# Final down-projection and post-FFN norm: last token block split into two column halves, with its sum of squares, gain and residual reworked

A Trainium2 kernel in raw Bass, reviewed for correctness before it was run.

## The reference

~~~python
import math
import jax, jax.numpy as jnp
from jax import lax
import numpy as np
D_MODEL = 1024
BATCH = 1
SEQ = 512
DEPTH = 1
CHUNK = 64
Q_BLOCK = 128
HEAD_DIM = 64
N_HEADS_SPARSE = 8
N_HEADS_SB = 8
W_SPARSE = N_HEADS_SPARSE * HEAD_DIM
W_SB = N_HEADS_SB * HEAD_DIM
N_IDX_HEADS = 8
IDX_DIM = 64
INDEX_TOPK = 256
N_BUCKETS = 32
MAX_DISTANCE = 128
D_FF = -(-8 * D_MODEL // (3 * 256)) * 256
RMS_EPS = 1e-6
IN_SIZES = (W_SPARSE, W_SPARSE, W_SPARSE,
            N_IDX_HEADS * IDX_DIM, IDX_DIM, N_IDX_HEADS,
            W_SB, W_SB, W_SB,
            D_MODEL, D_MODEL)
IN_WIDTH = sum(IN_SIZES)
kernel_name = 'hybrid_dsa_stickbreaking_block'
def rmsnorm(x, g):
    xf = x.astype(jnp.float32)
    y = xf * lax.rsqrt(jnp.mean(xf * xf, axis=-1, keepdims=True) + RMS_EPS) * g.astype(jnp.float32)
    return y.astype(x.dtype)
def split_columns(p):
    offs = np.cumsum(np.array(IN_SIZES))[:-1].tolist()
    return jnp.split(p, offs, axis=-1)
def t5_bucket(rel):
    nb = N_BUCKETS // 2
    max_exact = nb // 2
    ret = (rel > 0).astype(jnp.int32) * nb
    n = jnp.abs(rel)
    nf = jnp.maximum(n, 1).astype(jnp.float32)
    large = max_exact + (jnp.log(nf / max_exact) / math.log(MAX_DISTANCE / max_exact)
                         * (nb - max_exact)).astype(jnp.int32)
    large = jnp.minimum(large, nb - 1)
    return ret + jnp.where(n < max_exact, n, large)
def sparse_attention(q, k, v, q_idx, k_idx, w_idx, rel_bias):
    B, S, H, dh = q.shape
    top_k = min(INDEX_TOPK, S // 4)
    spos = jnp.arange(S)
    k_idx_f = k_idx.astype(jnp.float32)
    def block(blk):
        t0 = blk * Q_BLOCK
        tpos = t0 + jnp.arange(Q_BLOCK)
        qi = lax.dynamic_slice_in_dim(q_idx, t0, Q_BLOCK, axis=1).astype(jnp.float32)
        wi = lax.dynamic_slice_in_dim(w_idx, t0, Q_BLOCK, axis=1).astype(jnp.float32)
        dots = jax.nn.relu(jnp.einsum('bqhd,bsd->bqhs', qi, k_idx_f) * IDX_DIM ** -0.5)
        score = jnp.einsum('bqhs,bqh->bqs', dots, wi * N_IDX_HEADS ** -0.5)
        admissible = (spos[None, :] // CHUNK) <= (tpos[:, None] // CHUNK)
        score = jnp.where(admissible[None], score, -jnp.inf)
        top_val, top_idx = lax.top_k(score, top_k)
        valid = jnp.isfinite(top_val)
        k_sel = jax.vmap(lambda kb, ib: kb[ib])(k, top_idx).astype(jnp.float32)
        v_sel = jax.vmap(lambda vb, ib: vb[ib])(v, top_idx).astype(jnp.float32)
        qa = lax.dynamic_slice_in_dim(q, t0, Q_BLOCK, axis=1).astype(jnp.float32)
        logits = jnp.einsum('bqhd,bqkhd->bhqk', qa, k_sel) * dh ** -0.5
        rel = top_idx - tpos[None, :, None]
        bias = rel_bias.astype(jnp.float32)[t5_bucket(rel)]
        logits = logits + bias.transpose(0, 3, 1, 2)
        logits = jnp.where(valid[:, None], logits, -jnp.inf)
        p = jax.nn.softmax(logits, axis=-1)
        return jnp.einsum('bhqk,bqkhd->bqhd', p, v_sel).astype(q.dtype)
    o = lax.map(block, jnp.arange(S // Q_BLOCK))
    return o.transpose(1, 0, 2, 3, 4).reshape(B, S, H * dh)
def stick_breaking_attention(q, k, v):
    B, S, H, dh = q.shape
    spos = jnp.arange(S)
    kf = k.astype(jnp.float32)
    vf = v.astype(jnp.float32)
    def block(blk):
        t0 = blk * Q_BLOCK
        tpos = t0 + jnp.arange(Q_BLOCK)
        qb = lax.dynamic_slice_in_dim(q, t0, Q_BLOCK, axis=1).astype(jnp.float32)
        z = jnp.einsum('bqhd,bshd->bhqs', qb, kf) * dh ** -0.5
        causal = (spos[None, :] < tpos[:, None])[None, None]
        log_beta = jax.nn.log_sigmoid(z)
        log_keep = jnp.where(causal, log_beta - z, 0.0)
        between = lax.cumsum(log_keep, axis=3, reverse=True) - log_keep
        a = jnp.where(causal, jnp.exp(log_beta + between), 0.0)
        return jnp.einsum('bhqs,bshd->bqhd', a, vf).astype(q.dtype)
    o = lax.map(block, jnp.arange(S // Q_BLOCK))
    return o.transpose(1, 0, 2, 3, 4).reshape(B, S, H * dh)
def setup_inputs(seed: int = 0) -> dict:
    key = jax.random.key(seed)
    ks = jax.random.split(key, 16)
    f32 = jnp.float32
    def w(k, shape, fan_in):
        return jax.random.normal(k, shape, f32) * fan_in ** -0.5
    def gain(k):
        return 1.0 + 0.05 * jax.random.normal(k, (DEPTH, D_MODEL), f32)
    return {
        'x': jax.random.normal(ks[0], (BATCH, SEQ, D_MODEL), f32),
        'w_in': w(ks[1], (DEPTH, D_MODEL, IN_WIDTH), D_MODEL),
        'w_branch_sparse': w(ks[2], (DEPTH, W_SPARSE, D_MODEL), W_SPARSE),
        'w_branch_sb': w(ks[3], (DEPTH, W_SB, D_MODEL), W_SB),
        'w_out': w(ks[4], (DEPTH, D_MODEL, D_MODEL), D_MODEL),
        'w_gate_up': w(ks[5], (DEPTH, D_MODEL, 2 * D_FF), D_MODEL),
        'w_down': w(ks[6], (DEPTH, D_FF, D_MODEL), D_FF),
        'g_pre_mix': gain(ks[7]),
        'g_post_mix': gain(ks[8]),
        'g_pre_ffn': gain(ks[9]),
        'g_post_ffn': gain(ks[10]),
        'rel_bias': 0.5 * jax.random.normal(ks[11], (N_BUCKETS, N_HEADS_SPARSE), f32),
    }
def reference(x, w_in, w_branch_sparse, w_branch_sb, w_out, w_gate_up, w_down,
              g_pre_mix, g_post_mix, g_pre_ffn, g_post_ffn, rel_bias):
    B, S, _ = x.shape
    for l in range(DEPTH):
        h = rmsnorm(x, g_pre_mix[l])
        proj = h @ w_in[l]
        (qa, ka, va, qi, ki, wi, qb, kb, vb, gate_a, gate_b) = split_columns(proj)
        o_a = sparse_attention(
            qa.reshape(B, S, N_HEADS_SPARSE, HEAD_DIM),
            ka.reshape(B, S, N_HEADS_SPARSE, HEAD_DIM),
            va.reshape(B, S, N_HEADS_SPARSE, HEAD_DIM),
            qi.reshape(B, S, N_IDX_HEADS, IDX_DIM), ki, wi, rel_bias)
        o_b = stick_breaking_attention(
            qb.reshape(B, S, N_HEADS_SB, HEAD_DIM),
            kb.reshape(B, S, N_HEADS_SB, HEAD_DIM),
            vb.reshape(B, S, N_HEADS_SB, HEAD_DIM))
        m = (jax.nn.sigmoid(gate_a) * (o_a @ w_branch_sparse[l])
             + jax.nn.sigmoid(gate_b) * (o_b @ w_branch_sb[l]))
        x = x + rmsnorm(m @ w_out[l], g_post_mix[l])
        h = rmsnorm(x, g_pre_ffn[l])
        g, u = jnp.split(h @ w_gate_up[l], 2, axis=-1)
        x = x + rmsnorm((jax.nn.silu(g) * u) @ w_down[l], g_post_ffn[l])
    return x
_drawn_inputs = setup_inputs
def setup_inputs(seed=0):
    import zlib
    import numpy as np
    out = dict(_drawn_inputs(seed))
    spreads = {}
    factors = {}
    for name, (base, spread) in spreads.items():
        noise = np.random.default_rng([zlib.crc32(name.encode()), seed]).standard_normal(out[name].shape)
        drawn = base * np.exp(spread * noise) if base else spread * noise
        out[name] = __import__('jax').numpy.asarray(drawn.astype(out[name].dtype))
    for name, factor in factors.items():
        out[name] = (out[name] * factor).astype(out[name].dtype)
    return out
~~~

## The kernel before

This version passed the check below.

Parts that the change does not touch are left out, as marked.

~~~python
import math
from contextlib import ExitStack
import numpy as np
import concourse.bass as bass
from concourse import mybir
F32 = mybir.dt.float32
F32R = mybir.dt.float32r
ACT = mybir.ActivationFunctionType
ALU = mybir.AluOpType
P = 128
D, S = 1024, 512
KC = D // P
TB = S // P
HD = 64
HEADS = 8
PAIRS = HEADS // 2
CHUNK = 64
TOPK = min(256, S // 4)
FF = -(-8 * D // (3 * 256)) * 256
FC = FF // P
EPS = 1e-6
BUCKETS, MAX_DISTANCE = 32, 128
W = HEADS * HD
COL_QA, COL_KA, COL_VA, COL_QI = 0, W, 2 * W, 3 * W
COL_KI = 4 * W
COL_QB = COL_KI + HD + HEADS
COL_KB, COL_VB = COL_QB + W, COL_QB + 2 * W
COL_GA = COL_QB + 3 * W
COL_GB = COL_GA + D
KW = HD + HEADS
T_QI = 0
T_QKB = T_QI + PAIRS
T_V = T_QKB + 2 * PAIRS
T_QKA = T_V + KC
T_GA = T_QKA + 2 * PAIRS
T_GB = T_GA + KC
T_BR = T_GB + KC
T_OUT = T_BR + KC
T_UP = T_OUT + KC
T_DOWN = T_UP + 2 * FC
T_END = T_DOWN + FC
PACK = {4: 0, 3: 512, 1: 896, 2: 1024}
TRI = 1280
ALL = 2 * HEADS
FILL = T_BR - T_QKA
LAST = 4
REPLACED = -3.4e38
OUTSIDE = -3.0e38
MASKED = -1.0e30
FIRST_FILL = 16
STEPS = (4, 6, 1)
def fill_range(i, part):
    first = FIRST_FILL + i * sum(STEPS) + sum(STEPS[:part])
    return first, first + STEPS[part]
def tiles_ended(first, end):
    return [k for k in range(FILL) if first < (k + 1) * KC <= end]
def t5_bucket(rel):
# ... lines 58 to 74 left out
def build(nc, x, w_in, w_branch_sparse, w_branch_sb, w_out, w_gate_up, w_down,
          g_pre_mix, g_post_mix, g_pre_ffn, g_post_ffn, rel_bias, out):
    ctx = ExitStack()
    def sem(name):
        return ctx.enter_context(nc.semaphore(name))
    top = [0]
    def sb(name, cols, dt=F32, rows=P):
        shape = [rows] + (list(cols) if isinstance(cols, (list, tuple)) else [cols])
        t = nc.alloc_sbuf_tensor_at(name, shape, dt, offset=base + top[0])
        top[0] += -(-int(np.prod(shape[1:])) * 4 // 32) * 32
        return t
    base = -(-nc.sbuf_base // 512) * 512
    h_hi, h_lo = sb("h_hi", [KC, S], F32R), sb("h_lo", [KC, S], F32R)
    raw = sb("raw", [4, 1024])
    w_hi, w_lo = sb("w_hi", [2, 1024], F32R), sb("w_lo", [2, 1024], F32R)
    ident = sb("ident", P)
    big_ident = sb("big_ident", P, F32R)
    neg_tri = sb("neg_tri", [2, P], F32R)
    rel_in_rows = sb("rel_in_rows", HEADS, rows=BUCKETS)
    sumsq, var, std, rstd = (sb(n, 4 * TB) for n in ("sumsq", "var", "std", "rstd"))
    max8 = sb("max8", [3, 8])
    w_tok = sb("w_tok", [TB, HEADS])
    far = sb("far", HEADS)
    row_max, neg_max, p_sum, p_inv = (sb(n, [2, TB]) for n in ("row_max", "neg_max", "p_sum", "p_inv"))
    rel_t = sb("rel_t", BUCKETS, rows=HEADS)
    top[0] = zone1 = -(-top[0] // 512) * 512
    proj = sb("proj", [16, S])
    v_tok = sb("v_tok", [TB, 1024])
    o_hi, o_lo = sb("o_hi", [KC, S], F32R), sb("o_lo", [KC, S], F32R)
    score = sb("score", TRI)
    zone2 = top[0]
    e_buf = sb("e_buf", [2, TRI])
    keep_buf, ends = sb("keep_buf", TRI), sb("ends", TRI)
    a_hi, a_lo = sb("a_hi", TRI, F32R), sb("a_lo", TRI, F32R)
    q_twice, k_both = sb("q_twice", [2, S], F32R), sb("k_both", [2, S], F32R)
    q_lo = sb("q_lo", [2, S], F32R)
    v_hi, v_lo = sb("v_hi", [TB, P], F32R), sb("v_lo", [TB, P], F32R)
    bias_mask = sb("bias_mask", TRI)
# ... lines 113 to 147 left out
    ps = ctx.enter_context(nc.psum_tensor("ps", [P, 8, 512], F32))
    flat = ps[:, :, :].rearrange("p b n -> p (b n)")
    def bank(b, cols=512):
        return ps[:, b, 0:cols]
    Z = [2 * 512, 5 * 512]
    def z(s, a, b):
        return flat[:, Z[s] + a:Z[s] + b]
    f_dram = nc.dram_tensor("f_dram", (HEADS, 384), F32, kind="Internal").ap()
    f_copies = nc.dram_tensor("f_copies", (HEADS, P, 384), F32, kind="Internal").ap()
    def sems(*names):
        return [sem(n) for n in names]
    x_in_got, x1_in = sems(*(f"x_in_got{t}" for t in range(TB))), sems(*(f"x1_in{t}" for t in range(TB)))
    small_in, first_in, kw_in, far_in = sems("small_in", "first_in", "kw_in", "far_in")
    g_mix_in, g_ffn_in, g_out_in, wsb_in = sems("g_mix_in", "g_ffn_in", "g_out_in", "wsb_in")
    f_out, stored, toep_in = sem("f_out"), sem("stored"), sems("toep_in0", "toep_in1")
    raw_in, w_hi_done, w_lo_done, tile_done = sems("raw_in", "w_hi_done", "w_lo_done", "tile_done")
    acc_free, wo_lo_done = sems("acc_free", "wo_lo_done")
    squared, var_done, root_done, inverse_done = (
        sems(*(f"{n}{k}" for k in range(4))) for n in ("squared", "var_done", "root_done", "inverse_done"))
    x_normed, block_turned, h_hi_done, h_lo_done = sems("x_normed", "block_turned", "h_hi_done", "h_lo_done")
    block_done, y_normed, x1_done = sems("block_done", "y_normed", "x1_done")
    y_done = sems("y_done0", "y_done1")
    const, const_gp, const_ve, tri_in = sems("const", "const_gp", "const_ve", "tri_in")
    small_turned, small_kept, gain_spread = sems("small_turned", "small_kept", "gain_spread")
    kw_hi_done, kw_lo_done, kw_done, wi_done, w_tok_done = sems("kw_hi_done", "kw_lo_done", "kw_done", "wi_done", "w_tok_done")
    ki_hi_done, ki_halves_done, qi_hi_done, qi_lo_zeroed = sems("ki_hi_done", "ki_halves_done", "qi_hi_done", "qi_lo_zeroed")
    idx_scores, idx_relu, idx_summed = sems("idx_scores", "idx_relu", "idx_summed")
    round_max, round_replaced, mask_done = sems("round_max", "round_replaced", "mask_done")
    passed = sem("passed")
    v_done, va_kept, vb_kept = sems("v_done", "va_kept", "vb_kept")
    qk_hi_done, q_lo_done, qk_halves_done = sems("qk_hi_done", "q_lo_done", "qk_halves_done")
    v_hi_done, v_lo_done, scores_done = sems("v_hi_done", "v_lo_done", "scores_done")
    out_done, o_hi_done, o_lo_done = sems("out_done", "o_hi_done", "o_lo_done")
    ends_done, keep_done, beta_done, scan_done = sems("ends_done", "keep_done", "beta_done", "scan_done")
    a_hi_done, a_lo_done = sems("a_hi_done", "a_lo_done")
    bias_mask_done, logits_done, neg_max_done, exp_done = sems("bias_mask_done", "logits_done", "neg_max_done", "exp_done")
    p_inv_done, probs_done, probs_turned = sems("p_inv_done", "probs_done", "probs_turned")
    sigmoid_done, gated, mixed, summed = sems("sigmoid_done", "gated", "mixed", "summed")
    m_hi_done, m_lo_done = sems("m_hi_done", "m_lo_done")
    silu_done, act_done, d_hi_done, d_lo_done = sems("silu_done", "act_done", "d_hi_done", "d_lo_done")
# ... lines 188 to 197 left out
    def _(sp):
        sp.dma_start(rel_in_rows[:, :], rel_bias).then_inc(small_in, 16)
        sp.dma_start(g_in[:, :], g_pre_mix).then_inc(small_in, 16)
        for t in range(2):
            sp.dma_start(x_in[:, t, :], x_rows[:, t, :]).then_inc(x_in_got[t], 16)
        def pair(d, j, src, first=None):
            if not isinstance(d, int) or d >= 2:
                sp.wait_ge(w_lo_done, (d - 1) * 2)
# ... lines 206 to 209 left out
            for u in range(2):
                dst, s = src(raw[:, at((d % 2) * 2 + u), :], j, u)
                sp.dma_start(dst, s).then_inc(raw_in, 16)
        def cols(w, first, step_j, step_u):
            def src(dst, j, u):
                return dst.rearrange("p o (c n) -> p (o c) n", c=KC), w[:, :, at(first + j * step_j + u * step_u, P)]
# ... lines 216 to 265 left out
        for j in range(KC // 2):
            pair(T_BR // 2 + j, j, branch, branch_sb)
            if j == 2:
                sp.wait_ge(tile_done, T_BR + 1)
                for t in range(TB):
                    sp.dma_start(x1[:, t, :], x_rows[:, t, :]).then_inc(x1_in[t], 16)
            if j == 0:
                toeplitz_rows(HEADS - 1)
        def rows(w):
            def src(dst, j, u):
                return dst.rearrange("p o n -> p (o n)"), w[at((2 * j + u) * P, P), :]
            return src
        loop(T_OUT, KC // 2, rows(w_out[0]))
        sp.wait_ge(m_lo_done, KC)
        sp.dma_start(g_mix_row[:, :], g_post_mix[0:1, :].partition_broadcast(P)).then_inc(g_mix_in, 16)
        sp.dma_start(g_ffn_row[:, :], g_pre_ffn[0:1, :].partition_broadcast(P)).then_inc(g_ffn_in, 16)
        for j in range(2):
            sp.wait_ge(wo_lo_done, 2 * j + 2)
            pair(T_UP // 2 + j, j, cols(wup, 0, P, FF))
        sp.dma_start(g_out_row[:, :], g_post_ffn[0:1, :].partition_broadcast(P)).then_inc(g_out_in, 16)
        with sp.Fori(2, FC) as j:
            pair(j + T_UP // 2, j, cols(wup, 0, P, FF))
        loop(T_DOWN, FC // 2, rows(w_down[0]))
        for t in range(TB - 1):
            sp.wait_ge(y_done[t // 2], t % 2 + 1)
            sp.dma_start(out_rows[:, t, :], x1[:, t, :]).then_inc(stored, 16)
        for n in range(2):
            sp.wait_ge(y_done[n], 3 - n)
            half = slice(n * 512, (n + 1) * 512)
            sp.dma_start(out_rows[:, TB - 1, half], x1[:, TB - 1, half]).then_inc(stored, 16)
        sp.wait_ge(stored, 16 * (TB + 1))
    @block.tensor
    def _(pe):
        mm = nc.tensor.matmul
        def weights(t):
            pe.wait_ge(w_hi_done, t + 1)
            pe.wait_ge(w_lo_done, t + 1)
        def chunk_mms(acc, slot, c, first, last, a_hi_, a_lo_, hi=w_hi, lo=w_lo):
            whi_c = hi[:, slot, c * P:(c + 1) * P]
            wlo_c = lo[:, slot, c * P:(c + 1) * P]
            mm(acc, whi_c, a_hi_, start=first, stop=False)
            mm(acc, whi_c, a_lo_, start=False, stop=False)
            return mm(acc, wlo_c, a_hi_, start=False, stop=last)
        def proj_part(acc, slot, c0, c1):
            for c in range(c0, c1):
                ins = chunk_mms(acc, slot, c, c == 0, c == KC - 1, h_hi[:, c, :], h_lo[:, c, :])
# ... lines 312 to 318 left out
        def proj_tile(t, e, slot, acc):
            weights(t)
            if not isinstance(e, int) or e >= 2:
                pe.wait_ge(acc_free, e - 1)
            proj_part(acc, slot, 0, KC).then_inc(tile_done, 1)
        def token_block(t, slot, act_hi_, act_lo_, first, last, hi=w_hi, lo=w_lo):
            for p, (a, w) in enumerate(((act_hi_, hi), (act_hi_, lo), (act_lo_, hi))):
                for n in range(2):
                    ins = mm(bank(2 * t + n), a[:, t * P:(t + 1) * P], w[:, slot, n * 512:(n + 1) * 512],
                             start=first and p == 0, stop=last and p == 2)
            return ins
        def token_tile(slot, act_hi_, act_lo_, first, last, order=range(TB), before=None, signal=None,
                       hi=w_hi, lo=w_lo):
            for i, t in enumerate(order):
                if before:
                    before(i)
                ins = token_block(t, slot, act_hi_, act_lo_, first, last, hi, lo)
                if signal is not None and i < TB - 1:
                    ins.then_inc(signal, 1)
            return ins
        def block_by_block(end, hi, lo, acts, ready, before=None, lead=LAST):
            steps = [(t, i) for part in ((0, lead), (lead, LAST)) for t in range(2) for i in range(*part)]
            for t, i in steps + [(t, i) for t in range(2, TB) for i in range(LAST)]:
                if t == 0:
                    weights(end - LAST + i)
                    ready(i)
                if before:
                    before(t, i)
                ins = token_block(t, i, *acts[i], False, i == LAST - 1, hi, lo)
                if t == TB - 1:
                    ins.then_inc(tile_done, 1)
                elif i == LAST - 1:
                    ins.then_inc(block_done, 1)
        def turn(k, t, src):
            pe.wait_ge(x_normed, k * TB + t + 1)
            for c in range(KC):
                ins = nc.tensor.transpose(bank(2 * t + c // 4)[:, c % 4 * P:(c % 4 + 1) * P],
                                          src[:, t, c * P:(c + 1) * P], ident[:, :])
            ins.then_inc(block_turned, 1)
        def first_part(k, tile, u, t0, t1):
            if t0 == 0:
# ... lines 360 to 362 left out
            if t1 == TB:
                ins.then_inc(tile_done, 1)
        pe.wait_ge(const, 2)
        pe.wait_ge(small_in, 32)
# ... lines 367 to 408 left out
        for u in range(2):
            for half in range(2):
# ... lines 411 to 416 left out
                ins = proj_part(bank(u), u, 4 * half, 4 * half + 4)
            ins.then_inc(tile_done, 1)
        with pe.Fori(1, PAIRS) as j:
            for u in range(2):
# ... lines 421 to 425 left out
        for c in range(KC):
            weights(T_V + c)
            ins = token_tile(c % 2, h_hi[:, c, :], h_lo[:, c, :], c == 0, c == KC - 1,
                             order=(1, 2, 3, 0) if c == 0 else range(TB), before=v_banks if c == 0 else None,
                             signal=v_done if c == KC - 1 else None)
            ins.then_inc(tile_done, 1)
        def fill(first, end):
            for s in range(first, end):
                k, c = s // KC, s % KC
# ... lines 435 to 443 left out
                if c == KC - 1:
                    ins.then_inc(tile_done, 1)
        def scores(i):
            h = i % 2
# ... lines 448 to 505 left out
        for c in range(KC):
# ... lines 507 to 515 left out
            if c == 0:
                pe.wait_ge(o_lo_done, ALL)
            branch(c % 2, 3, 4).then_inc(tile_done, 1)
        def out_banks(i):
            if i == 0:
# ... lines 521 to 523 left out
        for c in range(KC // 2):
            pe.wait_ge(m_lo_done, c + 1)
            weights(T_OUT + c)
            token_tile(c % 2, m_hi[:, c, :], m_lo[:, c, :], c == 0, False,
                       order=(0, 2, 1, 3) if c == 0 else range(TB),
                       before=out_banks if c == 0 else None,
                       hi=w_hi if c < 2 else wx_hi, lo=w_lo if c < 2 else wx_lo).then_inc(tile_done, 1)
        def last_chunk_ready(i):
            pe.wait_ge(wo_lo_done, i + 1)
            pe.wait_ge(m_lo_done, KC - LAST + i + 1)
        def turn_finished(t, i):
            if t == TB - 1 and i in (0, 2):
# ... lines 536 to 544 left out
        def up(j):
            for u in range(2):
                for g in range(2):
                    weights(T_UP + 4 * j + 2 * u + g)
                    if g == 0:
                        pe.wait_ge(act_done, 2 * j + u + 1)
                    proj_part(bank(2 * u + g), g, 0, KC).then_inc(tile_done, 1)
        with pe.Fori(1, FC // 2) as j:
            up(j)
        def activations(c):
            pe.wait_ge(d_hi_done, c + 1)
            pe.wait_ge(d_lo_done, c + 1)
        def down(c, u, first, order=range(TB), before=None):
            weights(c + T_DOWN)
            activations(c)
            token_tile(u, d_hi[:, u, :], d_lo[:, u, :], first, False, order=order, before=before).then_inc(tile_done, 1)
        def down_banks(i):
            if i == 0:
                pe.wait_ge(act_done, 1 + FC)
            if i == TB - 1:
                pe.wait_ge(act_done, 2 + FC)
        down(0, 0, True, order=(0, 2, 3, 1), before=down_banks)
        down(1, 1, False)
        with pe.Fori(1, (FC - LAST) // 2) as j:
            for u in range(2):
                down(j * 2 + u, u, False)
        block_by_block(T_END, wd_hi, wd_lo, [(h_hi[:, i, :], h_lo[:, i, :]) for i in range(LAST)],
                       lambda i: activations(FC - LAST + i), lead=2)
    @block.scalar
    def _(sc):
        run = nc.scalar.activation
        def split(d, u):
            sc.wait_ge(raw_in, d * 32 + 32)
            if not isinstance(d, int) or d >= 1:
                sc.wait_ge(tile_done, d * 2 + (u - 1))
            run(w_hi[:, at(u), :], raw[:, at((d % 2) * 2 + u), :], ACT.Copy).then_inc(w_hi_done, 1)
        def read_out(t, u, slot, scale):
            sc.wait_ge(tile_done, t + 1)
            run(proj[:, at(slot), :], ps[:, at(u), :], ACT.Copy, scale=scale).then_inc(acc_free, 1)
        def split_qk(i):
            g, h = i // 2, i % 2
            r = slice(HD * h, HD * h + HD)
            sc.wait_ge(acc_free, 2 * g + (PAIRS + 2))
            if i >= 2:
                sc.wait_ge(scores_done, i - 1)
            run(q_twice[r, h, :], proj[r, 2 * g, :], ACT.Copy).then_inc(qk_hi_done, 1)
# ... lines 591 to 598 left out
        def square(k, t, src, dst):
            run(dst, src, ACT.Square, accum_out=sumsq[:, k * TB + t:k * TB + t + 1]).then_inc(squared[k], 1)
        def root(k, t):
            i = slice(k * TB + t, k * TB + t + 1)
            sc.wait_ge(var_done[k], t + 1)
            run(std[:, i], var[:, i], ACT.Sqrt).then_inc(root_done[k], 1)
        def block_banks(t):
            return flat[:, 2 * t * 512:(2 * t + 2) * 512].rearrange("p (c n) -> p c n", n=P)
        def round_turned(k, t):
            sc.wait_ge(block_turned, k * TB + t + 1)
            run(h_hi[:, :, t * P:(t + 1) * P], block_banks(t), ACT.Copy).then_inc(h_hi_done, 1)
        def square_x(t):
            sc.wait_ge(x_in_got[t], 16)
            if t:
                sc.wait_ge(squared[0], t)
            square(0, t, x_in[:, t, :], x_square[:, :])
        nc.scalar.preload_act_table(ACT.Sqrt)
# ... lines 616 to 632 left out
        for t in range(PAIRS):
# ... lines 634 to 637 left out
            split((t + 2) // 2, t % 2)
            sc.wait_ge(tile_done, t + 1)
            for h in range(2):
                r, o = slice(HD * h, HD * h + HD), slice(HD - HD * h, P - HD * h)
# ... lines 642 to 662 left out
        for t in range(TB):
            sc.wait_ge(*((v_done, t + 1) if t < TB - 1 else (tile_done, T_V + KC)))
            run(v_tok[:, t, 0:W], bank(2 * t), ACT.Copy).then_inc(va_kept, 1)
        split(T_QKA // 2, 1)
        split_v(0)
        nc.scalar.preload_act_table(ACT.Sigmoid)
        def tile_end(k):
            sc.wait_ge(tile_done, T_QKA + k + 1)
            slot = k + KC if k < KC else k - KC
            if k >= KC:
# ... lines 673 to 677 left out
            run(proj[:, slot, :], bank(k % 2), ACT.Copy,
                scale=HD ** -0.5 if k < KC and k % 2 == 0 else 1.0).then_inc(acc_free, 1)
            split((T_QKA + k + 2) // 2, k % 2)
        def tiles(first, end):
            for k in tiles_ended(first, end):
                tile_end(k)
# ... lines 684 to 739 left out
        split(T_OUT // 2, 1)
        sc.wait_ge(tile_done, T_BR)
        for u in range(2):
            sc.wait_ge(raw_in, T_OUT // 2 * 32 + 64)
            run(wx_hi[:, u, :], raw[:, (T_OUT + 2 + u) % 4, :], ACT.Copy).then_inc(w_hi_done, 1)
        for c in range(KC // 2, KC):
            sc.wait_ge(raw_in, (T_OUT + c) // 2 * 32 + 32)
            sc.wait_ge(m_lo_done, KC)
            run(wo_hi[:, c - KC // 2, :], raw[:, (T_OUT + c) % 4, :], ACT.Copy).then_inc(w_hi_done, 1)
        def square_sum(k, t, end_tile, blocks):
            if t < TB - 1:
                sc.wait_ge(block_done, blocks + t + 1)
            else:
                sc.wait_ge(tile_done, end_tile)
            square(k, t, ps[:, 2 * t:2 * t + 2, :].rearrange("p b n -> p (b n)"), y_buf[:, t, :])
        def square_x1(t):
            sc.wait_ge(x1_done, t + 1)
            square(2, t, x1[:, t, :], y_buf[:, t, :])
        for u in range(2):
            sc.wait_ge(raw_in, T_UP // 2 * 32 + 32)
            sc.wait_ge(tile_done, T_OUT + 1 + u)
            run(w_hi[:, u, :], raw[:, (T_UP + u) % 4, :], ACT.Copy).then_inc(w_hi_done, 1)
        sc.wait_ge(raw_in, T_UP // 2 * 32 + 64)
# ... lines 763 to 789 left out
        def up(j):
            for u in range(2):
                split(j * 2 + (T_UP // 2 + u + 1), 0)
                sc.wait_ge(act_done, j * 2 + (u + 1))
                run(silu[:, u, :], bank(2 * u), ACT.Silu).then_inc(silu_done, 1)
                split(j * 2 + (T_UP // 2 + u + 1), 1)
        sc.wait_ge(raw_in, T_UP // 2 * 32 + 96)
        for u in range(2):
            sc.wait_ge(tile_done, T_UP + u + 1)
            run(w_hi[:, u, :], raw[:, (T_UP + u) % 4, :], ACT.Copy).then_inc(w_hi_done, 1)
            if u == 0:
                run(silu[:, 0, :], bank(0), ACT.Silu).then_inc(silu_done, 1)
        sc.wait_ge(tile_done, T_UP + 3)
        run(silu[:, 1, :], bank(2), ACT.Silu).then_inc(silu_done, 1)
        with sc.Fori(1, FC // 2 - 1) as j:
            up(j)
        round_act(0, 0)
        round_act(1, 1)
        up(FC // 2 - 1)
        with sc.Fori(0, (FC - LAST) // 2 - 1) as j:
            for u in range(2):
                split(j + (T_DOWN // 2 + 1), u)
                round_act(j * 2 + (u + 2), u)
        sc.wait_ge(d_lo_done, 2 * LAST)
        for i in range(LAST):
            c = FC - LAST + i
            sc.wait_ge(raw_in, (T_DOWN + c) // 2 * 32 + 32)
            run(wd_hi[:, i, :], raw[:, (T_DOWN + c) % 4, :], ACT.Copy).then_inc(w_hi_done, 1)
            run(h_hi[:, i, :], act[:, c, :], ACT.Copy).then_inc(d_hi_done, 1)
        nc.scalar.preload_act_table(ACT.Sqrt)
        for t in range(TB):
            square_sum(3, t, T_END, TB - 1)
            root(3, t)
    @block.gpsimd
    def _(gp):
        sub = ALU.subtract
        nc.gpsimd.memset(one_row[:, :], 1.0).then_inc(const, 1)
        nc.gpsimd.memset(ident[:, :], 0.0).then_inc(const_gp, 1)
        gp.wait_ge(const_gp, 1)
        nc.gpsimd.affine_select(ident[:, :], ident[:, :], pattern=[[-1, P]], base=0, channel_multiplier=1,
                                compare_op=ALU.not_equal, fill=1.0).then_inc(const, 1)
        nc.gpsimd.memset(zeros8[:, :], 0.0).then_inc(const_gp, 1)
        nc.gpsimd.memset(tri_f[:, :, :], -1.0).then_inc(const_gp, 1)
        gp.wait_ge(const_gp, 3)
        nc.gpsimd.affine_select(tri_f[:, :, :], tri_f[:, :, :], pattern=[[0, 2], [1, P]], base=0, channel_multiplier=-1,
                                compare_op=ALU.is_ge, fill=0.0).then_inc(tri_in, 1)
        def split(d, u):
            gp.wait_ge(w_hi_done, d * 2 + (u + 1))
            nc.gpsimd.tensor_tensor(w_lo[:, at(u), :], raw[:, at((d % 2) * 2 + u), :], w_hi[:, at(u), :], sub).then_inc(w_lo_done, 1)
        def split_qk(i, tiles):
            g, h = i // 2, i % 2
            r = slice(HD * h, HD * h + HD)
            gp.wait_ge(w_lo_done, tiles)
            gp.wait_ge(q_lo_done, i + 2)
            gp.wait_ge(qk_hi_done, 2 * i + 1)
            nc.gpsimd.tensor_tensor(q_lo[r, h, :], proj[r, 2 * g, :], q_twice[r, h, :], sub).then_inc(q_lo_done, 1)
            gp.wait_ge(q_lo_done, i + 3)
        def split_v(g):
            gp.wait_ge(v_hi_done, g + 1)
            first = (g * P + W) % (2 * W)
            nc.gpsimd.tensor_tensor(v_lo[:, :, :], v_tok[:, :, first:first + P], v_hi[:, :, :], sub).then_inc(v_lo_done, 1)
        def bias_and_mask(j):
            gp.wait_ge(toep_in[j % 2], j // 2 * 16 + 16)
# ... lines 853 to 865 left out
        for h in range(2):
            if h:
                gp.wait_ge(qi_lo_zeroed, h)
            nc.gpsimd.memset(qi_lo[HD - HD * h:P - HD * h, h::2, :].bitcast(F32), 0.0).then_inc(qi_lo_zeroed, 1)
        gp.wait_ge(qi_lo_zeroed, 2)
        split(0, 0)
# ... lines 872 to 883 left out
        for h in range(2):
            if h:
                gp.wait_ge(q_lo_done, h)
            nc.gpsimd.memset(q_lo[HD - HD * h:P - HD * h, h, :].bitcast(F32), 0.0).then_inc(q_lo_done, 1)
        gp.wait_ge(q_lo_done, 2)
        split_qk(0, T_V + 2)
# ... lines 890 to 892 left out
        split_v(0)
        def tiles(first, end):
            for k in tiles_ended(first, end):
                split((T_QKA + k + 2) // 2, k % 2)
        def tiles_before(end):
            return T_QKA + 2 + len(tiles_ended(0, end))
        tiles(0, 8)
# ... lines 900 to 920 left out
        for u in range(2):
            gp.wait_ge(w_hi_done, T_OUT + u + 3)
            nc.gpsimd.tensor_tensor(wx_lo[:, u, :], raw[:, (T_OUT + 2 + u) % 4, :], wx_hi[:, u, :], sub).then_inc(w_lo_done, 1)
        gp.wait_ge(w_lo_done, T_OUT + 4)
        gp.sem_inc(w_lo_done, LAST)
        split(T_UP // 2, 0)
        split(T_UP // 2, 1)
        for u in range(2):
            gp.wait_ge(w_hi_done, T_UP + u + 3)
            nc.gpsimd.tensor_tensor(wu_lo[:, u, :], raw[:, (T_UP + 2 + u) % 4, :], wu_hi[:, u, :], sub).then_inc(w_lo_done, 1)
        with gp.Fori(T_UP // 2 + 2, (T_END - LAST) // 2) as d:
            for u in range(2):
                split(d, u)
        gp.wait_ge(d_lo_done, 4 * LAST)
        for i in range(LAST):
            t = T_END - LAST + i
            gp.wait_ge(w_hi_done, t + 1)
            nc.gpsimd.tensor_tensor(wd_lo[:, i, :], raw[:, t % 4, :], wd_hi[:, i, :], sub).then_inc(w_lo_done, 1)
        for t, cols in ((0, D), (1, D), (TB - 1, 512)):
            gp.wait_ge(y_normed, TB + t + 1)
            nc.gpsimd.tensor_tensor(x1[:, t, 0:cols], x1[:, t, 0:cols], y_buf[:, t, 0:cols], ALU.add).then_inc(y_done[0], 1)
    @block.vector
    def _(ve):
        stt, tt, ts = nc.vector.scalar_tensor_tensor, nc.vector.tensor_tensor, nc.vector.tensor_scalar
        sub = ALU.subtract
        def variance(k, t):
            i = slice(k * TB + t, k * TB + t + 1)
            ve.wait_ge(squared[k], t + 1)
            ts(var[:, i], sumsq[:, i], 1.0 / D, EPS, ALU.mult, ALU.add).then_inc(var_done[k], 1)
        def inverse(k, t):
            i = slice(k * TB + t, k * TB + t + 1)
            ve.wait_ge(root_done[k], t + 1)
            nc.vector.reciprocal(rstd[:, i], std[:, i]).then_inc(inverse_done[k], 1)
            ve.wait_ge(inverse_done[k], t + 1)
        def scale_rows(k, t, dst, src, gain):
            inverse(k, t)
            stt(dst, src, rstd[:, k * TB + t:k * TB + t + 1], gain, ALU.mult, ALU.mult).then_inc(x_normed, 1)
        def rest_turned(k, t):
            ve.wait_ge(h_hi_done, k * TB + t + 1)
            tt(h_lo[:, :, t * P:(t + 1) * P], flat[:, 2 * t * 512:(2 * t + 2) * 512].rearrange("p (c n) -> p c n", n=P),
               h_hi[:, :, t * P:(t + 1) * P], sub).then_inc(h_lo_done, 1)
        ve.sem_inc(act_done, 2)
        ve.wait_ge(small_turned, 1)
# ... lines 964 to 975 left out
        ve.wait_ge(kw_hi_done, 1)
        tt(kw_lo[:, :, :], kw_raw[:, :, :], kw_hi[:, :, :], sub).then_inc(kw_lo_done, 1)
        ve.wait_ge(tri_in, 1)
        nc.vector.tensor_copy(neg_tri[:, :, :], tri_f[:, :, :]).then_inc(const_ve, 1)
        ve.wait_ge(const, 1)
        ts(big_ident[:, :], ident[:, :], -MASKED, None, ALU.mult).then_inc(const_ve, 1)
        for t in range(PAIRS):
            if t == 2:
                ve.wait_ge(ki_hi_done, 2)
                tt(ki_both[HD:P, :], ps[0:HD, 2, :], ki_hi[0:HD, :], sub).then_inc(ki_halves_done, 1)
                nc.vector.tensor_copy(ki_both[0:HD, :], ki_hi[0:HD, :]).then_inc(ki_halves_done, 1)
                nc.vector.tensor_copy(ki_hi[HD:P, :], ki_hi[0:HD, :]).then_inc(ki_halves_done, 1)
# ... lines 988 to 1033 left out
        def other_halves(i):
# ... lines 1035 to 1037 left out
            nc.vector.tensor_copy(q_twice[o, h, :], q_twice[r, h, :]).then_inc(qk_halves_done, 1)
            tt(k_both[o, h, :], proj[r, 2 * g + 1, :], k_both[r, h, :], sub).then_inc(qk_halves_done, 1)
        other_halves(0)
        other_halves(1)
# ... lines 1042 to 1048 left out
        for t in range(TB):
            ve.wait_ge(*((v_done, t + 1) if t < TB - 1 else (tile_done, T_V + KC)))
            nc.vector.tensor_copy(v_tok[:, t, W:2 * W], bank(2 * t + 1)).then_inc(vb_kept, 1)
        def kept_after(i):
            ve.wait_ge(keep_done, i + 1)
# ... lines 1054 to 1060 left out
        def logits_and_max(i):
# ... lines 1062 to 1070 left out
            ve.wait_ge(logits_done, j + 1)
            ts(neg_max[:, h, :], row_max[:, h, :], -1.0, None, ALU.mult).then_inc(neg_max_done, 1)
        def normalise(i):
            j, h = i - HEADS, i % 2
# ... lines 1075 to 1081 left out
        def turned_lo(i):
            ve.wait_ge(a_hi_done, i + 1)
            tt(a_lo[:, :], z(1, 0, TRI), a_hi[:, :], sub).then_inc(a_lo_done, 1)
        def rest_out(i):
            r, chunk = slice(HD * (i % 2), HD * (i % 2) + HD), (i // 2 + PAIRS) % KC
            ve.wait_ge(o_hi_done, i + 1)
            tt(o_lo[r, chunk, :], ps[r, 5, :], o_hi[r, chunk, :], sub).then_inc(o_lo_done, 1)
        ve.wait_ge(ends_done, 2)
        kept_after(0)
# ... lines 1091 to 1105 left out
        for c in range(KC):
            u = c % 2
            ve.wait_ge(sigmoid_done, 2 * c + 2 if c else 3)
            ve.wait_ge(tile_done, T_BR + c + 1)
            tt(proj[:, c, :], proj[:, c, :], bank(4 * u + 2), ALU.mult).then_inc(gated, 1)
            tt(proj[:, KC + c, :], proj[:, KC + c, :], bank(4 * u + 3), ALU.mult).then_inc(mixed, 1)
            ve.wait_ge(gated, c + 1)
            ve.wait_ge(mixed, c + 1)
            tt(proj[:, c, :], proj[:, c, :], proj[:, KC + c, :], ALU.add).then_inc(summed, 1)
            ve.wait_ge(summed, c + 1)
            nc.vector.tensor_copy(m_hi[:, c, :], proj[:, c, :]).then_inc(m_hi_done, 1)
            ve.wait_ge(m_hi_done, c + 1)
            tt(m_lo[:, c, :], proj[:, c, :], m_hi[:, c, :], sub).then_inc(m_lo_done, 1)
        ve.wait_ge(m_lo_done, KC)
        for c in range(KC // 2, KC):
            ve.wait_ge(w_hi_done, T_OUT + c + 1)
            tt(wo_lo[:, c - KC // 2, :], raw[:, (T_OUT + c) % 4, :], wo_hi[:, c - KC // 2, :], sub).then_inc(wo_lo_done, 1)
        def scale_sum(k, norm, t, gain):
            inverse(norm, t)
            stt(y_buf[:, t, :], ps[:, 2 * t:2 * t + 2, :].rearrange("p b n -> p (b n)"),
                rstd[:, norm * TB + t:norm * TB + t + 1], gain[:, :], ALU.mult, ALU.mult).then_inc(y_normed, 1)
        def residual(k, t, done):
            ve.wait_ge(y_normed, k * TB + t + 1)
            tt(x1[:, t, :], x1[:, t, :], y_buf[:, t, :], ALU.add).then_inc(done, 1)
        ve.wait_ge(g_mix_in, 16)
        ve.wait_ge(g_ffn_in, 16)
# ... lines 1132 to 1158 left out
        def up(j):
            for u in range(2):
                ve.wait_ge(silu_done, j * 2 + (u + 1))
                ve.wait_ge(tile_done, j * 4 + (T_UP + 2 * u + 2))
                tt(act[:, at(j * 2 + u), :], silu[:, at(u), :], ps[:, 2 * u + 1:2 * u + 2, :], ALU.mult).then_inc(act_done, 1)
        def rest_act(j):
            for u in range(2):
                ve.wait_ge(d_hi_done, j * 2 + (u + 1))
                tt(d_lo[:, at(u), :], act[:, at(j * 2 + u), :], d_hi[:, at(u), :], sub).then_inc(d_lo_done, 1)
        with ve.Fori(0, FC // 2 - 1) as j:
            up(j)
        rest_act(0)
        up(FC // 2 - 1)
        with ve.Fori(1, (FC - LAST) // 2) as j:
            rest_act(j)
        for i in range(LAST):
            c = FC - LAST + i
            ve.wait_ge(d_hi_done, c + 1)
            tt(h_lo[:, i, :], act[:, c, :], h_hi[:, i, :], sub).then_inc(d_lo_done, 1)
        ve.wait_ge(g_out_in, 16)
        for t in range(TB - 1):
            variance(3, t)
            scale_sum(1, 3, t, g_out_row)
        residual(1, TB - 2, y_done[1])
        variance(3, TB - 1)
        inverse(3, TB - 1)
        t, i = TB - 1, 3 * TB + TB - 1
        for n in range(2):
            half = slice(n * 512, (n + 1) * 512)
            stt(y_buf[:, t, half], bank(2 * t + n), rstd[:, i:i + 1], g_out_row[:, half], ALU.mult, ALU.mult).then_inc(y_normed, 1)
        ve.wait_ge(y_normed, 2 * TB + 1)
        half = slice(512, D)
        tt(x1[:, t, half], x1[:, t, half], y_buf[:, t, half], ALU.add).then_inc(y_done[1], 1)
    ctx.close()
_INS = ["x", "w_in", "w_branch_sparse", "w_branch_sb", "w_out", "w_gate_up", "w_down",
        "g_pre_mix", "g_post_mix", "g_pre_ffn", "g_post_ffn", "rel_bias"]
def kernel(**inputs):
    import concourse.bacc as bacc
    from concourse.bass_utils import run_bass_kernel_spmd
    nc = bacc.Bacc("TRN2", target_bir_lowering=False, num_devices=1)
    arrays, args = {}, []
    for name in _INS:
        a = np.ascontiguousarray(inputs[name])
        arrays[f"in_{name}"] = a
        args.append(nc.dram_tensor(f"in_{name}", a.shape, mybir.dt.from_np(a.dtype), kind="ExternalInput").ap())
    args.append(nc.dram_tensor("out", (1, S, D), F32, kind="ExternalOutput").ap())
    build(nc, *args)
    return run_bass_kernel_spmd(nc, [arrays], core_ids=[0]).results[0]["out"]
~~~

## The change

The change shortens the tail after the last matmul. The last token block of the down projection is finished one 512-column half at a time, so ScalarE can square bank 6 and VectorE can apply the gain to it while TensorE still works on bank 7. The two partial sums of squares go to two columns and are combined into one variance. VectorE then does scaling and residual together in one `scalar_tensor_tensor` per half, and the SP queue stores each half as it completes.

~~~diff
--- before.py
+++ after.py
@@ -90,9 +90,9 @@
     ident = sb("ident", P)
     big_ident = sb("big_ident", P, F32R)
     neg_tri = sb("neg_tri", [2, P], F32R)
     rel_in_rows = sb("rel_in_rows", HEADS, rows=BUCKETS)
-    sumsq, var, std, rstd = (sb(n, 4 * TB) for n in ("sumsq", "var", "std", "rstd"))
+    sumsq, var, std, rstd = (sb(n, 4 * TB + 1) for n in ("sumsq", "var", "std", "rstd"))
     max8 = sb("max8", [3, 8])
     w_tok = sb("w_tok", [TB, HEADS])
     far = sb("far", HEADS)
     row_max, neg_max, p_sum, p_inv = (sb(n, [2, TB]) for n in ("row_max", "neg_max", "p_sum", "p_inv"))
@@ -165,9 +165,9 @@
     squared, var_done, root_done, inverse_done = (
         sems(*(f"{n}{k}" for k in range(4))) for n in ("squared", "var_done", "root_done", "inverse_done"))
     x_normed, block_turned, h_hi_done, h_lo_done = sems("x_normed", "block_turned", "h_hi_done", "h_lo_done")
     block_done, y_normed, x1_done = sems("block_done", "y_normed", "x1_done")
-    y_done = sems("y_done0", "y_done1")
+    y_done, half_var = sems("y_done0", "y_done1"), sem("half_var")
     const, const_gp, const_ve, tri_in = sems("const", "const_gp", "const_ve", "tri_in")
     small_turned, small_kept, gain_spread = sems("small_turned", "small_kept", "gain_spread")
     kw_hi_done, kw_lo_done, kw_done, wi_done, w_tok_done = sems("kw_hi_done", "kw_lo_done", "kw_done", "wi_done", "w_tok_done")
     ki_hi_done, ki_halves_done, qi_hi_done, qi_lo_zeroed = sems("ki_hi_done", "ki_halves_done", "qi_hi_done", "qi_lo_zeroed")
@@ -289,9 +289,9 @@
         for t in range(TB - 1):
             sp.wait_ge(y_done[t // 2], t % 2 + 1)
             sp.dma_start(out_rows[:, t, :], x1[:, t, :]).then_inc(stored, 16)
         for n in range(2):
-            sp.wait_ge(y_done[n], 3 - n)
+            sp.wait_ge(y_done[1], 2 + n)
             half = slice(n * 512, (n + 1) * 512)
             sp.dma_start(out_rows[:, TB - 1, half], x1[:, TB - 1, half]).then_inc(stored, 16)
         sp.wait_ge(stored, 16 * (TB + 1))
     @block.tensor
@@ -335,11 +335,18 @@
                 ins = token_block(t, slot, act_hi_, act_lo_, first, last, hi, lo)
                 if signal is not None and i < TB - 1:
                     ins.then_inc(signal, 1)
             return ins
-        def block_by_block(end, hi, lo, acts, ready, before=None, lead=LAST):
+        def block_in_halves(t, hi, lo, acts):
+            for n in range(2):
+                for i, (a_h, a_l) in enumerate(acts):
+                    for p, (a, w) in enumerate(((a_h, hi), (a_h, lo), (a_l, hi))):
+                        ins = mm(bank(2 * t + n), a[:, t * P:(t + 1) * P], w[:, i, n * 512:(n + 1) * 512],
+                                 start=False, stop=i == LAST - 1 and p == 2)
+                ins.then_inc(tile_done if n else block_done, 1)
+        def block_by_block(end, hi, lo, acts, ready, before=None, lead=LAST, blocks=TB):
             steps = [(t, i) for part in ((0, lead), (lead, LAST)) for t in range(2) for i in range(*part)]
-            for t, i in steps + [(t, i) for t in range(2, TB) for i in range(LAST)]:
+            for t, i in steps + [(t, i) for t in range(2, blocks) for i in range(LAST)]:
                 if t == 0:
                     weights(end - LAST + i)
                     ready(i)
                 if before:
@@ -568,9 +575,10 @@
         with pe.Fori(1, (FC - LAST) // 2) as j:
             for u in range(2):
                 down(j * 2 + u, u, False)
         block_by_block(T_END, wd_hi, wd_lo, [(h_hi[:, i, :], h_lo[:, i, :]) for i in range(LAST)],
-                       lambda i: activations(FC - LAST + i), lead=2)
+                       lambda i: activations(FC - LAST + i), lead=2, blocks=TB - 1)
+        block_in_halves(TB - 1, wd_hi, wd_lo, [(h_hi[:, i, :], h_lo[:, i, :]) for i in range(LAST)])
     @block.scalar
     def _(sc):
         run = nc.scalar.activation
         def split(d, u):
@@ -816,11 +824,19 @@
             sc.wait_ge(raw_in, (T_DOWN + c) // 2 * 32 + 32)
             run(wd_hi[:, i, :], raw[:, (T_DOWN + c) % 4, :], ACT.Copy).then_inc(w_hi_done, 1)
             run(h_hi[:, i, :], act[:, c, :], ACT.Copy).then_inc(d_hi_done, 1)
         nc.scalar.preload_act_table(ACT.Sqrt)
-        for t in range(TB):
+        for t in range(TB - 1):
             square_sum(3, t, T_END, TB - 1)
             root(3, t)
+        for n in range(2):
+            if n == 0:
+                sc.wait_ge(block_done, 2 * (TB - 1) + 1)
+            else:
+                sc.wait_ge(tile_done, T_END)
+            k = 4 * TB - 1 + n
+            run(silu[:, n, :], bank(2 * TB - 2 + n), ACT.Square, accum_out=sumsq[:, k:k + 1]).then_inc(squared[3], 1)
+        root(3, TB - 1)
     @block.gpsimd
     def _(gp):
         sub = ALU.subtract
         nc.gpsimd.memset(one_row[:, :], 1.0).then_inc(const, 1)
@@ -935,11 +951,11 @@
         for i in range(LAST):
             t = T_END - LAST + i
             gp.wait_ge(w_hi_done, t + 1)
             nc.gpsimd.tensor_tensor(wd_lo[:, i, :], raw[:, t % 4, :], wd_hi[:, i, :], sub).then_inc(w_lo_done, 1)
-        for t, cols in ((0, D), (1, D), (TB - 1, 512)):
+        for t in range(2):
             gp.wait_ge(y_normed, TB + t + 1)
-            nc.gpsimd.tensor_tensor(x1[:, t, 0:cols], x1[:, t, 0:cols], y_buf[:, t, 0:cols], ALU.add).then_inc(y_done[0], 1)
+            nc.gpsimd.tensor_tensor(x1[:, t, :], x1[:, t, :], y_buf[:, t, :], ALU.add).then_inc(y_done[0], 1)
     @block.vector
     def _(ve):
         stt, tt, ts = nc.vector.scalar_tensor_tensor, nc.vector.tensor_tensor, nc.vector.tensor_scalar
         sub = ALU.subtract
@@ -1179,17 +1195,21 @@
         for t in range(TB - 1):
             variance(3, t)
             scale_sum(1, 3, t, g_out_row)
         residual(1, TB - 2, y_done[1])
-        variance(3, TB - 1)
-        inverse(3, TB - 1)
-        t, i = TB - 1, 3 * TB + TB - 1
-        for n in range(2):
-            half = slice(n * 512, (n + 1) * 512)
-            stt(y_buf[:, t, half], bank(2 * t + n), rstd[:, i:i + 1], g_out_row[:, half], ALU.mult, ALU.mult).then_inc(y_normed, 1)
+        t, i = TB - 1, 4 * TB - 1
+        halves = [slice(n * 512, (n + 1) * 512) for n in range(2)]
+        ve.wait_ge(squared[3], TB)
+        tt(y_buf[:, t, halves[0]], bank(2 * t), g_out_row[:, halves[0]], ALU.mult).then_inc(y_normed, 1)
+        ts(var[:, i + 1:i + 2], sumsq[:, i:i + 1], 1.0 / D, EPS, ALU.mult, ALU.add).then_inc(half_var, 1)
+        ve.wait_ge(half_var, 1)
+        ve.wait_ge(squared[3], TB + 1)
+        ts(var[:, i:i + 1], sumsq[:, i + 1:i + 2], 1.0 / D, var[:, i + 1:i + 2], ALU.mult, ALU.add).then_inc(var_done[3], 1)
+        tt(y_buf[:, t, halves[1]], bank(2 * t + 1), g_out_row[:, halves[1]], ALU.mult).then_inc(y_normed, 1)
+        inverse(3, t)
         ve.wait_ge(y_normed, 2 * TB + 1)
-        half = slice(512, D)
-        tt(x1[:, t, half], x1[:, t, half], y_buf[:, t, half], ALU.add).then_inc(y_done[1], 1)
+        for half in halves:
+            stt(x1[:, t, half], y_buf[:, t, half], rstd[:, i:i + 1], x1[:, t, half], ALU.mult, ALU.add).then_inc(y_done[1], 1)
     ctx.close()
 _INS = ["x", "w_in", "w_branch_sparse", "w_branch_sb", "w_out", "w_gate_up", "w_down",
         "g_pre_mix", "g_post_mix", "g_pre_ffn", "g_post_ffn", "rel_bias"]
 def kernel(**inputs):
~~~

## The check

The check is the build for the chip, then a run in the instruction-level simulator with its race detector on. The run must end, and the outputs must be finite and agree with the reference within bounds. The ways it can end:

A. it passes
B. a data race: two accesses to the same memory (SBUF, PSUM or DRAM) that nothing orders, a PSUM bank conflict among them
C. a semaphore race: a wait that different increments can meet, or an increment or clear that is not ordered with a wait and can change what the wait sees
D. deadlock or hang: instructions wait on each other for ever, whether the build finds the cycle, the simulator stops, or the run times out
E. NaN or inf turns up in an output or on the way
F. wrong values: finite, but they differ from the reference by more than the check allows
G. a read of memory that was never written or still holds another tile's data, or an access out of bounds
H. the build refuses the kernel: no space, an operand or instruction that the hardware rules do not allow, or a check of the builder such as low-precision accumulation
I. the chip stops the program with an error

## The review, before the run

**`tile_done` (TensorE increments; SP, ScalarE and VectorE wait on absolute values).** This is the riskiest count.
- The constants give T_UP = 60, T_DOWN = 104, FC = 22 and T_END = 126.
- The down phase must therefore add 22. `down(0…)`, `down(1…)` and `Fori(1, (FC - LAST) // 2)`, which is 8 trips of two, add 18 and bring the count to 122.
- Before the change, `block_by_block` supplied the last four. Its line `if t == TB - 1: ins.then_inc(tile_done, 1)` ran once for each of `i` = 0..3 and reached 126.
- The call now passes `blocks=TB - 1`, so t never equals 3 and that branch adds nothing.
- `block_in_halves` has one line, `ins.then_inc(tile_done if n else block_done, 1)`, at the level of the `n` loop. It adds one to `block_done` for n = 0 and one to `tile_done` for n = 1.
- The final value is 123. ScalarE still waits with `sc.wait_ge(tile_done, T_END)`, which is 126.

Slack elsewhere cannot supply the missing three. In the passing version the same wait guarded the read of the last block, so a total above 126 would have released that read early. The visible phases also add up exactly: QKB 8, V 8, fill 24, branch 8, out 4+4, up 4+40. No `sem_inc` on `tile_done` is added by the diff.

**What follows from the stuck wait.**
- ScalarE stops before the Square of bank 7, so `squared[3]` stays at 4 (three blocks plus half 0).
- VectorE passes `ve.wait_ge(squared[3], TB)`, then stops at `ve.wait_ge(squared[3], TB + 1)`.
- `y_done[1]` stays at 1, from `residual(1, TB - 2, y_done[1])`. SP then stops at `sp.wait_ge(y_done[1], 2 + n)` with n = 0, and the last two stores never issue.

**`block_done`.** The out phase gives 3, the down phase gives 3 for t = 0..2, and half 0 gives the seventh. The wait `2 * (TB - 1) + 1` is 7, so it is correct.

**`y_normed`, `y_done`, `half_var`.**
- `y_normed` is 4 from the out norm, 7 after t = 0..2, then 8 and 9. The waits up to `2 * TB + 1` match.
- GpSimd gives `y_done[0]` two increments, and SP needs 1 and 2.
- `y_done[1]` would reach 3, as SP expects.
- `half_var` has one increment and one wait.

**PSUM.** Half 0 lies in bank 6 and half 1 in bank 7, so ScalarE and VectorE read bank 6 while TensorE writes bank 7. VectorE reads bank 6 only after ScalarE's Square, through `squared[3]`. `start=False` is right because the down phase already opened these banks with `down(0, 0, True, …)`. Each half covers all four chunks and all three split products.

**SBUF.**
- `silu` is reused as the square's dump. VectorE's last read of it is in `up(FC // 2 - 1)`, which precedes the later `rest_act` increments behind ScalarE's `d_lo_done` wait. Its placement is in omitted lines, so aliasing with `wd_hi` or `wd_lo` cannot be excluded by reading.
- With the extra statistics column, indices 15 and 16 lie within the 17. The statistics tiles grow by only 32 bytes each.
- `y_buf` block 3 is written only by VectorE here. GpSimd no longer touches block 3 of `x1`.

**Numerics.** var = s1/D + (s0/D + EPS) is the right mean. y·g·rstd + x1 matches the reference up to rounding. The per-partition second scalar of `ts` is a legal [P, 1] operand.

**Least trusted place:** the `tile_done` increment in `block_in_halves` against `sc.wait_ge(tile_done, T_END)`. It is short by LAST − 1 = 3.

Chances: A 3%, B 2%, C 1%, D 91%, E 0.5%, F 0.5%, G 0.5%, H 1%, I 0.5%.
Forecast: D

## The result

The version deadlocked.

~~~text
DeadlockException: Deadlock detected!
simulate(): machine quiescent with 11 timeline(s) still parked — deadlock:
  core 0 I-4364: parked on DeviceAcquire { device: Engine { engine: Activation, component: WAIT_STAGE }, role: OTHER, parts: DeviceParts { mask: 65535, mode: 0 } }
  core 0 I-4364: parked on SemWait { wait: SyncWait { sync_type: semaphore, id: 123, ant_name: Some("tile_done"), wait_mode: sem_ge_imm, wait_value: Some(126), wait_reg: None }, receive_overhead_ns: 8 }
  core 0 I-4366: parked on DeviceAcquire { device: Engine { engine: Activation, component: WAIT_STAGE }, role: OTHER, parts: DeviceParts { mask: 65535, mode: 0 } }
  core 0 I-515: parked on SemWait { wait: SyncWait { sync_type: semaphore, id: 150, ant_name: Some("y_done1"), wait_mode: sem_ge_imm, wait_value: Some(2), wait_reg: None }, receive_overhead_ns: 0 }
  core 0 I-5519: parked on SemWait { wait: SyncWait { sync_type: semaphore, id: 129, ant_name: Some("squared3"), wait_mode: sem_ge_imm, wait_value: Some(5), wait_reg: None }, receive_overhead_ns: 7 }
  core 0 I-5520: parked on DeviceAcquire { device: Engine { engine: DVE, component: WAIT_STAGE }, role: OTHER, parts: DeviceParts { mask: 65535, mode: 0 } }
  core 0 I-5522: parked on DeviceAcquire { device: Engine { engine: DVE, component: WAIT_STAGE }, role: OTHER, parts: DeviceParts { mask: 65535, mode: 0 } }
  core 0 I-5524: parked on DeviceAcquire { device: Engine { engine: DVE, component: WAIT_STAGE }, role: OTHER, parts: DeviceParts { mask: 65535, mode: 0 } }
  core 0 I-5529: parked on DeviceAcquire { device: Engine { engine: Activation, component: WAIT_STAGE }, role: OTHER, parts: DeviceParts { mask: 65535, mode: 0 } }
  core 0 I-5535: parked on SemWait { wait: SyncWait { sync_type: semaphore, id: 97, ant_name: Some("barrier_Pool_Activation_PE_DVE_SP_release"), wait_mode: sem_ge_imm, wait_value: Some(1), wait_reg: None }, receive_overhead_ns: 12 }
  core 0 I-5541: parked on SemWait { wait: SyncWait { sync_type: semaphore, id: 96, ant_name: Some("barrier_Pool_Activation_PE_DVE_SP_gather"), wait_mode: sem_ge_imm, wait_value: Some(4), wait_reg: None }, receive_overhead_ns: 8 }
  The program has branches, so an instruction said to be still to come may never run.
  Core 0: ACT is stuck at I-4364 (Activation, kernel.py:837): tile_done (Sem123) is 123 and must be >= 126. Everything found on this core that adds to it has run; PE I-3500 (Matmult, kernel.py:343) is the last in program order.
[cut]
~~~

## The repair

A later version passed the same check. Against the failing version:

~~~diff
--- before.py
+++ after.py
@@ -826,19 +826,19 @@
             run(h_hi[:, i, :], act[:, c, :], ACT.Copy).then_inc(d_hi_done, 1)
         nc.scalar.preload_act_table(ACT.Sqrt)
         for t in range(TB - 1):
             square_sum(3, t, T_END, TB - 1)
             root(3, t)
         for n in range(2):
             if n == 0:
                 sc.wait_ge(block_done, 2 * (TB - 1) + 1)
             else:
-                sc.wait_ge(tile_done, T_END)
+                sc.wait_ge(tile_done, T_END - LAST + 1)
             k = 4 * TB - 1 + n
             run(silu[:, n, :], bank(2 * TB - 2 + n), ACT.Square, accum_out=sumsq[:, k:k + 1]).then_inc(squared[3], 1)
         root(3, TB - 1)
     @block.gpsimd
     def _(gp):
         sub = ALU.subtract
         nc.gpsimd.memset(one_row[:, :], 1.0).then_inc(const, 1)
         nc.gpsimd.memset(ident[:, :], 0.0).then_inc(const_gp, 1)
         gp.wait_ge(const_gp, 1)
~~~

## Why

**The fault.** The change removed three increments of `tile_done` and kept an absolute wait that counted them. Before it, the final `block_by_block` call reached t = 3, where `if t == TB - 1: ins.then_inc(tile_done, 1)` ran for each of the `LAST` = 4 chunks. The new call passes `blocks=TB - 1`, so t stops at 2 and that branch never runs.

Its replacement, `ins.then_inc(tile_done if n else block_done, 1)`, stands at the level of the `n` loop. It adds one to `block_done` for n = 0 and one to `tile_done` for n = 1.

**The arithmetic.** T_DOWN is 104, FC is 22 and T_END is 126. Two unrolled `down` calls and eight loop trips of two give 18, so `tile_done` is 122 when the last four chunks begin. The old code added 4 and reached 126. The new code adds 1 and reaches 123.

**The order of events.** The waiter is ScalarE. After three calls of `square_sum` and `root`, and the Square of half 0, it comes to the n = 1 trip, which waits with `sc.wait_ge(tile_done, T_END)`. The only source in the lines shown is TensorE, whose last increment in code order is the n = 1 trip of `block_in_halves`, the end of its program. That increment has run, so ScalarE waits for increments that do not exist. This is not a cycle.

The tool says the same: "tile_done (Sem123) is 123 and must be >= 126. Everything found on this core that adds to it has run". Counted from the diff's line numbers, `kernel.py:837` is the Square in ScalarE's last loop, and `kernel.py:343` is the `mm` in `block_in_halves`.

The other data waits follow from this one:
- VectorE, further on, needs `ve.wait_ge(squared[3], TB + 1)`. The fifth increment belongs to the stopped Square, so it parks on `squared3` with wait value 5.
- VectorE therefore never reaches its last two `y_done[1]` increments, and only the one from `residual` has come.
- SP parks on `y_done1` with wait value 2, before the last two stores.
- The parked barrier entries are consistent with engines that never reach the end.

**The repair.** The wait becomes `T_END - LAST + 1`, which is 123. TensorE's `tile_done` increments come in program order, 122 of them are earlier tiles, and the 123rd is attached to the last matmul of half 1. The wait therefore still means that bank 7 is finished. This is a cure and does not weaken the ordering.

`T_END` itself could not simply be lowered. It also counts weight tiles, in `weights(end - LAST + i)` and in GpSimd's split loop, and all 126 of those are still produced. The `T_END` passed to `square_sum` is now unused, because t < 3 takes the `block_done` branch.

The repair is that one line. The half sums, the reuse of `silu`, the extra statistics column, the second scalar operand, the residual and the store waits are unchanged in the version that passed, so none of them caused the failure.

**Not settled.** Nothing shown says whether the split shortens the tail.

## On a chip

A chip would hang too: no instruction is left to raise `tile_done` from 123 to 126, so the wait is never met and the run would end in the runtime's execution timeout, with the last block's two stores never issued. This rests on the counts in the code and on the Trainium skill's "Debugging Trainium Hangs", which lists unsatisfiable semaphore waits as a cause of kernel hangs; it was not run on a chip.

## The review in hindsight

The review was right in both letter and cause. The deciding step was to read the nesting of the two increments: the old one "ran once for each of `i` = 0..3", the new one once for each half. It then carried the total forward: "The final value is 123. ScalarE still waits with `sc.wait_ge(tile_done, T_END)`, which is 126." The tool printed both numbers.

It also guarded against increments in the omitted lines. The old wait at 126 protected the read of the last block, so a larger total would already have released that read early in the version that passed.

The chain it drew, `squared[3]` stuck at 4 and `y_done[1]` at 1, matches the parked waits for 5 and 2. It left the placement of `silu` open, since that is declared in lines left out. The repaired version passes with the same reuse, so that doubt did not become a fault.

## What to carry to other kernels

When a loop that signals a semaphore is restructured, count its increments before and after, at the loop level where `then_inc` stands, and recompute every absolute wait that includes them. One constant may serve several counters: here `T_END` stayed right for weight tiles and became wrong for `tile_done`. Set the wait to the number that the intended instruction itself produces, then check that this number is reachable and that no other increment can bring the count there before that instruction has completed.
